# A change to a kernel

A Trainium2 kernel in Tile for eight cores. Each change is traced through the code before it is run; then its result is given, and at the end why.

## The inputs

From the reference program:

~~~python
D_MODEL = 1024
BATCH = 1
SEQ = 512
DEPTH = 2
CHUNK = 64
Q_BLOCK = 128
N_BUCKETS = 32
MAX_DISTANCE = 128
EPS = 1e-6
A_HEADS = D_MODEL // 256
A_QK_DIM = 64
A_V_DIM = 2 * A_QK_DIM
A_WIDTH = A_HEADS * A_V_DIM
CONV_CH = D_MODEL // 2
CONV_WIDTH = 31
EVEN_IN = 3 * A_WIDTH + 2 * CONV_CH
GLA_HEADS = 4
GLA_KEY = D_MODEL // 2
GLA_VAL = D_MODEL
GLA_DK = GLA_KEY // GLA_HEADS
GLA_DV = GLA_VAL // GLA_HEADS
GATE_RANK = 16
GATE_TAU = 16.0
ODD_IN = 2 * GLA_KEY + 2 * GLA_VAL + GATE_RANK
PEER_HEADS = 8
N_KEYS = 128
N_EXPERTS = N_KEYS * N_KEYS
PEER_TOPK = 16
PEER_KEY_DIM = 256
PEER_HALF = PEER_KEY_DIM // 2
TOKEN_BLOCK = 128
kernel_name = "hybrid_diffattn_conformer_gla_peer"
_drawn_inputs = setup_float32
def setup_float32(seed: int = 0) -> dict:
    key = jax.random.key(0)
    ks = iter(jax.random.split(key, 32))
    f32 = jnp.float32
    n_even = (DEPTH + 1) // 2
    n_odd = DEPTH // 2
    def nrm(shape, scale):
        return jax.random.normal(next(ks), shape, f32) * scale
    def gain(shape):
        return 1.0 + nrm(shape, 0.02)
    return {
        "x": nrm((BATCH, SEQ, D_MODEL), 1.0),
        "rel_bias": nrm((N_BUCKETS, A_HEADS), 0.1),
        "ln_mix": gain((DEPTH, D_MODEL)),
        "ln_ffn": gain((DEPTH, D_MODEL)),
        "even_w_in": nrm((n_even, D_MODEL, EVEN_IN), D_MODEL ** -0.5),
        "lam_q1": nrm((n_even, A_QK_DIM), 0.1),
        "lam_k1": nrm((n_even, A_QK_DIM), 0.1),
        "lam_q2": nrm((n_even, A_QK_DIM), 0.1),
        "lam_k2": nrm((n_even, A_QK_DIM), 0.1),
        "subln_g": gain((n_even, A_V_DIM)),
        "conv_w": nrm((n_even, CONV_WIDTH, CONV_CH), CONV_WIDTH ** -0.5),
        "conv_b": nrm((n_even, CONV_CH), 0.02),
        "conv_ln_g": gain((n_even, CONV_CH)),
        "conv_ln_b": nrm((n_even, CONV_CH), 0.02),
        "even_w_out": nrm((n_even, A_WIDTH + CONV_CH, D_MODEL), (A_WIDTH + CONV_CH) ** -0.5),
        "odd_w_in": nrm((n_odd, D_MODEL, ODD_IN), D_MODEL ** -0.5),
        "w_gate2": nrm((n_odd, GATE_RANK, GLA_KEY), GATE_RANK ** -0.5),
        "b_gate2": nrm((n_odd, GLA_KEY), 0.1),
        "gla_norm_g": gain((n_odd, GLA_DV)),
        "odd_w_out": nrm((n_odd, GLA_VAL, D_MODEL), GLA_VAL ** -0.5),
        "peer_w_query": nrm((DEPTH, D_MODEL, PEER_HEADS * PEER_KEY_DIM), D_MODEL ** -0.5),
        "peer_sub_keys": nrm((DEPTH, PEER_HEADS, 2, N_KEYS, PEER_HALF), PEER_HALF ** -0.5),
        "peer_u": nrm((DEPTH, N_EXPERTS, D_MODEL), D_MODEL ** -0.5),
        "peer_v": nrm((DEPTH, N_EXPERTS, D_MODEL), 0.25),
        "ln_final": gain((D_MODEL,)),
    }
def setup_float32(seed=0):
    import zlib
    import numpy as np
    out = dict(_drawn_inputs(seed))
    spreads = {}
    factors = {'lam_q1': 63.302,
     'conv_ln_g': 2.825,
     'conv_ln_b': 3.035,
     'gla_norm_g': 14.551,
     'ln_final': 8.117,
     'ln_ffn': 3.034,
     'subln_g': 2.951}
    for name, (base, spread) in spreads.items():
        noise = np.random.default_rng([zlib.crc32(name.encode()), seed]).standard_normal(out[name].shape)
        drawn = base * np.exp(spread * noise) if base else spread * noise
        out[name] = __import__('jax').numpy.asarray(drawn.astype(out[name].dtype))
    for name, factor in factors.items():
        out[name] = (out[name] * factor).astype(out[name].dtype)
    return out
def setup_inputs():
    return {k: jnp.asarray(v).astype(jnp.bfloat16) for k, v in setup_float32(0).items()}
~~~

## The kernel

This version passes the check below. Parts that the changes do not touch are left out, as marked.

~~~python
import math
import numpy as np
from concourse import bass, mybir
F32 = mybir.dt.float32
F16 = mybir.dt.float16
BF16 = mybir.dt.bfloat16
I32 = mybir.dt.int32
ACT = mybir.ActivationFunctionType
OP = mybir.AluOpType
AX = mybir.AxisListType
RG = [list(range(8))]
C8 = ("core_a", "core_b", "hbm")
C4 = ("core_a", "core_b")
NG = 2
T = 512
GT = T // NG
D = 1024
# ... lines 18 to 28 left out
def _bucket(rel):
    nb, me = 16, 8
    ret = np.where(rel > 0, nb, 0)
    n = np.abs(rel)
    nf = np.maximum(n, 1).astype(np.float32)
    large = me + (np.log(nf / np.float32(me)) / np.float32(math.log(16.0)) * np.float32(nb - me)).astype(np.int32)
    large = np.minimum(large, nb - 1)
    return ret + np.where(n < me, n, large)
# ... lines 37 to 39 left out
        self.pe, self.dve, self.act, self.lat, self.at = pe, dve, act, lat, at
class _Stream:
    def __init__(self, gen, after=(), t0=0.0, prio=0.0):
        self.gen, self.t0, self.prio = gen, t0, prio
        self.after = [a if isinstance(a, tuple) else (a, 0.0) for a in after]
# ... lines 45 to 47 left out
class _Clock(dict):
    def dma(self, nbytes):
        self["dma"] = max(self["dma"], self["now"] + 1.0) + max(nbytes / 345e3, 0.36)
        return self["dma"] + 1.0
def _weave(streams, clk):
    streams = sorted(streams, key=lambda s: s.prio)
    while True:
        best = []
        for s in streams:
            if s.done or any(not a.done for a, _ in s.after):
                continue
            if not s.started:
                s.started = True
                s.ready = max([s.t0] + [a.ready + lag for a, lag in s.after])
                s.cost = next(s.gen)
            c = s.cost
            start = max(s.ready, c.at)
            for r in ("pe", "dve", "act"):
                if getattr(c, r):
                    start = max(start, clk[r])
                    break
            best.append((start, s))
# ... lines 70 to 72 left out
        lo = min(b[0] for b in best)
        start, s = next(b for b in best if b[0] <= lo + 0.25)
        c = s.cost
        t = clk["now"] = start
        if c.pe:
            t = clk["pe"] = max(t, clk["pe"]) + c.pe
        e = t
        for r in ("dve", "act"):
            w = getattr(c, r)
            if w:
                clk[r] = max(t, clk[r]) + w
                e = max(e, clk[r])
# ... lines 85 to 89 left out
C = _Step
def kernel(tc, ins, outs):
    nc = tc.nc
    V, S, P, G, SY = nc.vector, nc.scalar, nc.tensor, nc.gpsimd, nc.sync
    ET = mybir.EngineType
    clk = _Clock(pe=0.0, dve=0.0, act=0.0, dma=0.0, now=0.0)
    AT = {}
    pid = SY.partition_id()
    p64 = SY.snap(pid * 64)
    p128 = SY.snap(pid * 128)
    hd = SY.snap((pid // 2) * 128)
    from contextlib import ExitStack
    with ExitStack() as es:
# ... lines 103 to 109 stand in the diff
        es.enter_context(tc.manual_schedule(engines={ET.PE, ET.Activation, ET.DVE, ET.SP}))
        def coll(out_ap, in_ap, stream, **kw):
            with tc.collective(replica_groups=RG, shared_outs=[out_ap], sems=1, stream=stream) as cc:
                (recv,) = cc.sems
                n = cc.remote_dma_broadcast_einops(out_ap, in_ap, remote_sem=recv, **kw)
                cc.wait_inc(recv, n, acquire=[out_ap])
        def bmm(ps):
# ... lines 117 to 119 left out
        def const(arr, dt, name, pool=cst, tag=None):
            t = pool.tile(list(arr.shape), dt, name=name, **({"tag": tag} if tag else {}))
            d = nc.inline_tensor(np.ascontiguousarray(arr), name=name + "_c")
            SY.dma_start(t[:], d[:])
            return t
        eye = np.eye(128, dtype=np.float32)
        x_nat = one.tile([128, 4, D], BF16, name="x_nat", tag="t8")
        xv = ins["x"][0].rearrange("(t p) d -> p t d", p=128)
        SY.dma_start(x_nat[:, 0:2, :], xv[:, 0:2, :])
        AT["x0"] = clk.dma(2 ** 19)
        w_in = ins["even_w_in"][0].rearrange("(k p) c -> p k c", p=128)
        wa0 = one.tile([128, 8, 384], BF16, name="wa0", tag="wab")
        gp = one.tile([81, 128], F16, name="gp")
        gpb = gp[:].bitcast(BF16)
        V.memset(gp[:], 0.0)
        id16 = const(eye.astype(np.float16), F16, "id16")
        cvw = ins["conv_w"][0]
        SY.dma_start(gpb[0:16, :], ins["ln_mix"].rearrange("l (k p) -> (l k) p", p=128))
        SY.dma_start(gpb[64:79, :], cvw[0:30, :].rearrange("(k o) c -> k (o c)", o=2))
        SY.dma_start(gpb[79:80, 0:64], cvw[30:31, :])
# ... lines 140 to 145 stand in the diff
                         ins[n][0].rearrange("(r c) -> r c", c=64).unsqueeze(1).broadcast_to([8, 2, 64]))
# ... lines 147 to 167 stand in the diff
        g_ffn = [gn[:, 16:24], gn[:, 24:32]]
        g_fin = gn[:, 32:40]
        g_sub = gn[:, 40:41]
        g_gla = gn[:, 41:43]
        lngh = gn[:, 43:51]
# ... lines 173 to 179 stand in the diff
        ones16 = cst.tile([128, 128], BF16, name="ones16")
        V.memset(ones16[:], 1.0)
        onesc = cst.tile([128, 128], F16, name="onesc")
        V.memset(onesc[:], 1.0 / 1024.0)
        onescb = cst.tile([128, 128], BF16, name="onescb")
        V.memset(onescb[:], 1.0 / 1024.0)
        qT = one.tile([128, T], F16, name="qT", tag="qT")
# ... lines 187 to 192 left out
        wg2 = cst.tile([32, 128], BF16, name="wg2")
        V.memset(wg2[:], 0.0)
        za = one.tile([32, GT], F16, name="za")
        V.memset(za[:], 1.0)
        V.tensor_copy(idb[:], id16[:])
        wo0 = one.tile([128, 8, D], BF16, name="wo0", tag="wo")
        nlam = cst.tile([128, 1], F32, name="nlam")
        bt = cst.tile([128, 512], F16, name="bt")
        diag = one.tile([128, 16, 128], BF16, name="diag", tag="sxy")
        hT = [one.tile([128, 8, GT], F16, name=f"hT{g}", tag=f"ag{g}") for g in range(NG)]
        XT = [one.tile([128, 8, 32], F32, name=f"XT{g}") for g in range(NG)]
        state = one.tile([128, 128], F32, name="state")
        iota4 = cst.tile([128, 128, 4], F16, name="iota4")
        iotn = cst.tile([128, 128], I32, name="iotn")
        tri_t = cst.tile([128, 128], F16, name="tri")
        cind_t = cst.tile([128, 2], F16, name="cind")
        skT = one.tile([128, 16, 128], BF16, name="skT")
        WQ, VT, UT, WB, WO1 = [None], [None], [None], [None], [None]
        RA, XN, AG, RQ, JF, GR, CO, RV = ([None] * NG for _ in range(8))
        def rsqrt(x, y, a, b):
            w = x.shape[-1] / 960.0
            st = C(dve=0.07 + w, lat=0.1)
            yield st
            V.tensor_scalar(a.bitcast(I32), x.bitcast(I32), 1, None, OP.logical_shift_right)
            yield st
            V.tensor_scalar(y.bitcast(I32), a.bitcast(I32), -1.0, float(0x5F3759DF), OP.mult, OP.add)
            for _ in range(2):
                yield st
                V.tensor_tensor(b, y, x, OP.mult)
                yield st
                V.scalar_tensor_tensor(b, b, -0.5, y, OP.mult, OP.mult)
                yield st
                V.scalar_tensor_tensor(y, b, 1.5, y, OP.add, OP.mult)
        ss0 = cst.tile([128, 4], F32, name="ss0")
        r0t = [cst.tile([128, 3, 2], F32, name=f"r0t{g}") for g in range(NG)]
        def rsq_act(y, ps, scale):
            S.activation(y, ps, ACT.Ln, scale=scale, bias=epst[0:ps.shape[0], :])
            S.activation(y, y, ACT.Exp, scale=-0.5)
        LNEXP = "natural_log_exp_and_others"
        def st_vec():
            yield C(pe=0.1, dve=0.2, at=AT["gp"])
            tp = ptp.tile([128, 8, 128], BF16, name="tpg", tag="tp")
            P.transpose(tp[:, 0, 0:81], gpb[:, :], idb[0:81, 0:81])
            V.tensor_copy(gn[:], tp[:, 0, 0:81])
            yield C()
# ... lines 238 to 245 stand in the diff
            V.tensor_scalar_mul(gn[:, 43:59], gn[:, 43:59], 0.5)
            lamp = one.tile([128, 2, 64], F32, name="lamp", tag="bo0")
            V.tensor_tensor(lamp[:], lamt[:, 0:4:2, :], lamt[:, 1:4:2, :], OP.mult)
            lams = cst.tile([128, 2], F32, name="lams")
            V.tensor_reduce(lams[:], lamp[:], AX.X, OP.add)
            lame = cst.tile([128, 2], F32, name="lame")
            S.activation(lame[:], lams[:], ACT.Exp)
# ... lines 253 to 264 stand in the diff
            V.tensor_scalar(s, s, 1.0 / D, EPS, OP.mult, OP.add)
            yield from rsqrt(s, r[:, 0, :], r[:, 1, :], r[:, 2, :])
            for j in range(2):
                yield C(dve=0.4)
                tt = 2 * g + j
                xs = two.tile([128, D], F16, name="xs", tag="ohA")
                V.tensor_scalar(xs[:], x_nat[:, tt, :], r[:, 0, j:j + 1], None, OP.mult)
                yield C(pe=0.8, dve=0.0 if j else 0.6, act=0.9 if j else 0.0, lat=0.2)
                tp = ptp.tile([128, 8, 128], F16, name="tpx", tag="tp")
                for k in range(8):
                    P.transpose(tp[:, k, :], xs[:, k * 128:(k + 1) * 128], id16[:])
                if j:
                    S.copy(hT[g][:, :, j * 128:j * 128 + 128], tp[:])
# ... lines 278 to 286 stand in the diff
                P.matmul(fps[:, 0:hi - lo], rbb[:], oh_t[:, lo:hi], start=True, stop=True)
                S.copy(frow[:, lo:hi], fps[:, 0:hi - lo])
# ... lines 289 to 317 stand in the diff
            c0 = g * GT
            yield C(pe=1.05, dve=0.33, act=0.26)
            ps = bmm("a")
            for k in range(8):
                P.matmul(ps[:, 0:256], wa[:, k, 0:128], h[:, k, :], start=k == 0, stop=k == 7)
            V.tensor_scalar_mul(qT[0:64, c0:c0 + GT], ps[0:64, 0:256], 0.125)
            S.copy(kT[0:64, c0:c0 + GT], ps[64:128, 0:256])
            yield C(pe=1.05, dve=0.8, act=0.3)
            ps = bmm("a")
            for k in range(8):
                P.matmul(ps[:, 0:256], wa[:, k, 128:256], h[:, k, :], start=k == 0, stop=k == 7)
            th = one.tile([64, GT], F32, name="th", tag="gt")
            S.activation(th[:], ps[64:128, 0:256], ACT.Tanh, scale=0.5)
            V.tensor_scalar(th[:], th[:], 0.5, 0.5, OP.mult, OP.add)
            V.tensor_tensor(ub[0:64, 30 + c0:30 + c0 + GT], ps[0:64, 0:256], th[:], OP.mult)
            V.tensor_copy(ub[64:128, 29 + c0:29 + c0 + GT], ub[0:64, 30 + c0:30 + c0 + GT])
            yield C(pe=1.05, act=0.3)
            ps = bmm("a")
            for j in range(2):
                for k in range(8):
                    P.matmul(ps[:, j * 128:(j + 1) * 128], h[:, k, j * 128:(j + 1) * 128], wa[:, k, 256:384],
                             start=k == 0, stop=k == 7)
            S.copy(vv[:, 2 * g:2 * g + 2, :], ps[:, 0:256].rearrange("p (j c) -> p j c", j=2))
        SA = [one.tile([128, 8, 64], F16, name=f"sndA{g}", tag=f"snd{g}") for g in range(NG)]
        def st_ac(g):
            c0 = g * GT
            yield C(pe=2.1, act=0.4)
            ps = bmm("a")
# ... lines 346 to 351 stand in the diff
            w = nk / 960.0
            yield C(pe=0.4, dve=0.07 + w, lat=0.1)
# ... lines 354 to 363 stand in the diff
            rz = two.tile([128, 1], F32, name="rz")
            V.reciprocal(rz[:], zz[:])
            V.tensor_scalar(pe[:, 0:nk], pe[:, 0:nk], rz[:], None, OP.mult)
            yield C(pe=0.1 * (j + 1), act=0.1 + w, lat=0.1)
# ... lines 368 to 374 stand in the diff
            for b in range(j + 1):
                P.matmul(po[:, 0:128], vv[:, b, :], pT[:, b, :], start=b == 0, stop=b == j)
            S.copy(SA[g][:, jl * 4:jl * 4 + 4, 0:32], po[:, 0:128].rearrange("p (s t) -> p s t", t=32))
        def st_ax(g):
            yield C(lat=3.0)
            rcv = one.tile([128, 8, 64], F16, name=f"rcvA{g}", tag=f"rcvA{g}")
            RA[g] = rcv
            coll(rcv[:], SA[g][:], f"g{g}", rearrange="R p S c -> S p R c")
        def rs_tiles(g, n):
            t = [one.tile([128, n], F32, name=f"rs{k}{g}_{n}", tag=f"rs{k}{g}_{n}") for k in range(4)]
            return [u[:] for u in t]
        def norm(g, gn_, out_dt, act=True):
            x = XT[g]
            if act:
                S.preload_act_table_set(LNEXP)
            yield C(act=0.3, dve=0.35)
            sq = one.tile([128, 8, 32], BF16, name=f"nsq{g}", tag=f"sq{g}")
            S.activation(sq[:], x[:], ACT.Square)
            xg = one.tile([128, 8, 32], F32, name=f"nxg{g}", tag=f"xg{g}")
            V.tensor_tensor(xg[:], x[:], gn_.unsqueeze(2).broadcast_to([128, 8, 32]), OP.mult)
            m, y, a, b = rs_tiles(g, 32)
            if act:
                yield C(pe=0.22, act=0.3, lat=0.5)
            else:
                yield C(pe=0.22, dve=0.1, lat=0.3)
            ps = bsm(g, "n")
            for k in range(8):
                P.matmul(ps[:, 0:32], ones16[:], sq[:, k, :], start=k == 0, stop=k == 7)
            if act:
                rsq_act(y, ps[:, 0:32], 1.0 / D)
            else:
                V.tensor_scalar(m, ps[:, 0:32], 1.0 / D, EPS, OP.mult, OP.add)
                yield from rsqrt(m, y, a, b)
            yield C(dve=0.34, lat=0.1)
            xn = one.tile([128, 8, 32], out_dt, name=f"xn{g}", tag=f"xn{g}")
            V.tensor_tensor(xn[:], xg[:], y.unsqueeze(1).broadcast_to([128, 8, 32]), OP.mult)
            XN[g] = xn
        def gather(g, kmajor=False):
            ag = one.tile([128, 8, 8, 32], F16, name=f"ag{g}", tag=f"ag{g}")
            AG[g] = ag
            xn = XN[g]
# ... lines 416 to 428 left out
        def st_b1(g):
# ... lines 430 to 442 left out
            yield from rsqrt(m, y, a, b)
            yield C(dve=0.26, lat=0.1)
            ca = one.tile([128, 4, 32], F16, name=f"bca{g}", tag=f"bca{g}")
            V.scalar_tensor_tensor(ca[:].rearrange("p h t -> p (h t)"), ov, g_sub, y, OP.mult, OP.mult)
            CA[g] = ca
        CA, CC = [None] * NG, [None] * NG
        def st_b2(g):
# ... lines 450 to 453 left out
            for k in range(8):
                P.matmul(pm[:, 0:32], onesc[:], rcv[:, k, 32:64], start=k == 0, stop=k == 7)
# ... lines 456 to 462 left out
            S.activation(csq[:], cen[:], ACT.Square)
            yield C(pe=0.13, dve=0.1, lat=0.3)
            pv = bsm(g, "b")
            for k in range(8):
                P.matmul(pv[:, 0:32], onescb[:], csq[:, k, :], start=k == 0, stop=k == 7)
            m, y, a, b = rs_tiles(g, 32)
            V.tensor_scalar_add(m, pv[:, 0:32], EPS)
            yield C(dve=0.34)
            V.tensor_tensor(cen[:], cen[:], lngh.unsqueeze(2).broadcast_to([128, 8, 32]), OP.mult)
            yield from rsqrt(m, y, a, b)
            yield C(dve=0.34, lat=0.1)
            V.tensor_tensor(cen[:], cen[:], y.unsqueeze(1).broadcast_to([128, 8, 32]), OP.mult)
            yield C(dve=0.34, lat=0.1)
            V.tensor_tensor(cen[:], cen[:], lnbh.unsqueeze(2).broadcast_to([128, 8, 32]), OP.add)
            yield C(act=0.3, lat=0.1)
            tn = one.tile([128, 8, 32], F32, name=f"ctn{g}", tag=f"xg{g}")
            S.activation(tn[:], cen[:], ACT.Tanh)
            yield C(dve=0.4, lat=0.1)
            cc = one.tile([128, 4, 32], F16, name=f"bcc{g}", tag=f"bcc{g}")
            for i in range(2):
                q = slice(64 * i, 64 * i + 64)
                V.scalar_tensor_tensor(cc[q, :, :], tn[q, i:8:2, :], 1.0, cen[q, i:8:2, :], OP.add, OP.mult)
# ... lines 485 to 539 stand in the diff
            xn = XN[g]
            q = one.tile([128, 16, 32], F16, name=f"rq{g}", tag="kT" if g else "qT")
            RQ[g] = q
            for h in range(2):
# ... lines 544 to 550 stand in the diff
            q = RQ[g]
            yield C(pe=0.45, dve=0.6, lat=0.1)
            sc = bsm(g, "sc")
            for h in range(8):
                for p in range(2):
                    s = (h % 2) * 2 + p
                    P.matmul(sc[32 * (h // 2):32 * (h // 2) + 32, s * 128:(s + 1) * 128], q[:, 2 * h + p, :],
                             skT[:, 2 * h + p, :], start=True, stop=True)
            sxy = one.tile([128, 2, 4, 128], F32, name="sxy", tag="sxy")
            sx = sxy[:, 0]
# ... lines 561 to 563 left out
            sy = sxy[:, 1]
# ... lines 565 to 575 left out
            yield from top16([v16[:, s // 2, s % 2, :] for s in range(4)], [sx[:, s, :] for s in range(4)],
# ... lines 577 to 582 left out
            def grid(src, dst):
                o = 0
                for a, n, b in SEG:
                    V.tensor_tensor(dst[:, :, o:o + n * b].rearrange("p h (a b) -> p h a b", b=b),
                                    src[:, :, 0, a:a + n].unsqueeze(3).broadcast_to([128, 2, n, b]),
                                    src[:, :, 1, 0:b].unsqueeze(2).broadcast_to([128, 2, n, b]), OP.add)
# ... lines 589 to 607 left out
            V.tensor_scalar(ctmp[:], e[:], -1.0, 1.0, OP.mult, OP.add)
            V.reciprocal(ctmp[:], ctmp[:])
            V.scalar_tensor_tensor(e[:], e[:], 1.0, ctmp[:], OP.add, OP.mult)
            for h in hs:
                V.scalar_tensor_tensor(e[:, h, :], cand[:, h, :], c16[:, h, 15:16], e[:, h, :], OP.is_ge, OP.mult)
            yield C(dve=0.6)
            z = one.tile([128, 2], F32, name="z")
            V.scalar_tensor_tensor(code[:], e[:], 1000.0, code[:], OP.mult, OP.add)
            V.tensor_tensor(ctmp[:], e[:], e[:], OP.mult)
            V.tensor_reduce(z[:], ctmp[:], AX.X, OP.add)
            m16 = one.tile([128, 32], F32, name="m16")
            yield from top16([m16[:, h * 16:h * 16 + 16] for h in hs], [code[:, h, :] for h in hs],
# ... lines 620 to 626 left out
            V.tensor_scalar(rzb[:], rz[:].unsqueeze(2).broadcast_to([128, 2, 16]), 1e-6, None, OP.mult)
# ... lines 628 to 640 left out
            V.tensor_tensor(gu[:], gu[:], gu[:], OP.mult)
            V.tensor_tensor(jf[:, 2, :], gu[:], zT[:], OP.mult)
        def st_rg(g):
            jf = JF[g]
            def tb(i, lo, n):
                return jf[:, i, lo * 4:(lo + n) * 4].rearrange("p (b t) -> p b t", t=4).unsqueeze(2).broadcast_to([128, n, 128, 4])
            gs = one.tile([128, 8, 16, 32], F16, name="gs", tag="t8")
# ... lines 648 to 654 stand in the diff
                V.tensor_tensor(B[:], B[:], tb(2, b0, 2), OP.mult)
                yield C(pe=0.9, act=0.96, lat=-0.96)
                for b in range(2):
                    pg = bsm(g, "g")
                    for t in range(4):
                        P.matmul(pg[:, t * 128:(t + 1) * 128], B[:, b, :, t], A[:, b, :, t], start=True, stop=True)
                    t0 = (b0 + b) * 4
                    S.copy(gs[:, :, :, t0:t0 + 4].rearrange("p s i t -> p t (s i)"), pg[:].rearrange("p (t c) -> p t c", t=4))
            yield C(lat=4.5)
            gr = one.tile([128, 8, 16, 32], F16, name=f"gr{g}", tag=f"gr{g}")
            GR[g] = gr
            coll(gr[:].rearrange("p r i t -> p r (i t)"), gs[:].rearrange("p r i t -> p r (i t)"), f"g{g}",
                 rearrange="R p S c -> S p R c")
        def st_u(g):
            ut, ag = UT[0], AG[g]
            co = one.tile([128, 16, GT], F16, name=f"co{g}", tag=f"co{g}")
            CO[g] = co
            for i0 in range(0, 16, 2):
                ps = bmm("u")
                for i in range(2):
                    yield C(pe=1.05, act=0.48 if i else 0.0, lat=-0.48 if i else 0.0)
                    for k in range(8):
# ... lines 677 to 700 stand in the diff
            coll(rcv[:].rearrange("p r k t -> p r (k t)"), snd[:].rearrange("p r k t -> p r (k t)"), f"g{g}",
                 rearrange="R p S c -> S p R c")
        def reduce(g):
            yield C(pe=1.05, dve=0.34, lat=0.2)
            rcv = RV[g]
            ps = bsm(g, "r")
            for r in range(8):
                P.matmul(ps[:, 0:256], id16[:], rcv[:, r, :, :].rearrange("p k t -> p (k t)"), start=r == 0, stop=r == 7)
            V.tensor_tensor(XT[g][:], ps[:, 0:256].rearrange("p (k t) -> p k t", t=32), XT[g][:], OP.add)
        def st_lg():
            yield C()
            clk.dma(2 ** 21)
            w2 = ins["odd_w_in"][0].rearrange("(k p) c -> p k c", p=128)
            wb = one.tile([128, 8, 528], BF16, name="wb", tag="wab")
            WB[0] = wb
            SY.dma_start(wb[:, :, 0:128], w2[:, :, bass.ds(hd, 128)])
            SY.dma_start(wb[:, :, 128:256], w2[:, :, bass.ds(512 + hd, 128)])
            SY.dma_start(wb[:, :, 256:384], w2[:, :, bass.ds(1024 + p128, 128)])
            SY.dma_start(wb[:, :, 384:512], w2[:, :, bass.ds(2048 + p128, 128)])
            SY.dma_start(wb[:, :, 512:528], w2[:, :, 3072:3088])
            SY.dma_start(wg2[0:16, :], ins["w_gate2"][0])
            SY.dma_start(wg2[16:17, :], ins["b_gate2"][:, :])
            tri = np.zeros((128, 128), np.float32)
            cind = np.zeros((128, 2), np.float32)
# ... lines 725 to 728 left out
            for t, arr, n in ((tri_t, tri, "tri"), (cind_t, cind, "cind")):
                d = nc.inline_tensor(arr.astype(np.float16), name=n + "_c")
                SY.dma_start(t[:], d[:])
        def st_lw():
            yield C()
            clk.dma(2 ** 21)
            wo1 = one.tile([128, 8, D], BF16, name="wo1", tag="wo")
            WO1[0] = wo1
            SY.dma_start(wo1[:], ins["odd_w_out"][0].rearrange("(k p) c -> p k c", p=128))
        def st_c1(g):
            yield from reduce(g)
            yield from norm(g, g_mix[1], F16, g == 0)
# ... lines 741 to 743 left out
        def st_g(g):
# ... lines 745 to 814 left out
            snd = one.tile([128, 8, 48], F32, name=f"sndG{g}", tag=f"snd{g}")
# ... lines 816 to 821 left out
            P.matmul(pss[:, 0:256], ones16[:], osq[:], start=True, stop=True)
            V.tensor_copy(snd[:, :, 16:48], pss[:, 0:256].rearrange("p (s t) -> p s t", t=32))
            rcv = one.tile([128, 8, 48], F32, name=f"rcvG{g}", tag=f"rcvA{g}")
            RG_[g] = rcv
            coll(rcv[:], snd[:], f"g{g}", rearrange="R p S c -> S p R c")
        def st_h(g):
# ... lines 828 to 832 left out
            V.tensor_tensor(m.rearrange("p (h t) -> p h t", t=32), ssv[:, 0:8:2, :], ssv[:, 1:8:2, :], OP.add)
            yield C(dve=0.2, lat=0.1)
            V.tensor_scalar(m, m, 1.0 / 256, EPS, OP.mult, OP.add)
            yield from rsqrt(m, y, a, b)
            yield C(dve=0.5, lat=0.1)
            cat = one.tile([128, 8, 32], F16, name=f"hcat{g}", tag=f"sq{g}")
            for i in range(2):
                V.scalar_tensor_tensor(cat[:, i:8:2, :], og[:, i:8:2, :], g_gla[:, i:i + 1],
                                       y.rearrange("p (h t) -> p h t", t=32), OP.mult, OP.mult)
            yield from w_out(g, WO1[0], [cat[:, i, :] for i in range(8)])
            yield from norm(g, g_ffn[1], F16, g == 0)
            yield C(lat=0.2)
            gather(g)
        YA = [None] * NG
        def st_f(g):
            yield from reduce(g)
            yield from norm(g, g_fin, F16)
            y = XN[g]
            yield C(pe=0.9, act=0.9)
            tp = ptp.tile([128, 8, 128], F16, name="tpy", tag="tp")
            for k in range(8):
                P.transpose(tp[0:32, k, :], y[:, k, :], id16[:])
            yo = two.tile([32, D], BF16, name="yo", tag="ohA")
            S.copy(yo[:], tp[0:32, :, :].rearrange("p k d -> p (k d)"))
            ya = one.tile([32, 8, D], BF16, name=f"ya{g}", tag="wo" if g else "utq")
            coll(ya[:], yo[:], f"g{g}", repeat="R t d -> S t R d")
            SY.dma_start(outs[0][0, g * GT:(g + 1) * GT, :].rearrange("(r t) d -> t r d", t=32), ya[:])
        def K(gen, *after, t0=0.0, prio=0.0):
            s = _Stream(gen, after, t0, prio)
            streams.append(s)
# ... lines 863 to 870 stand in the diff
        own = K(st_own(), bias, ap[1], prio=2)
        late = K(st_late(), bias, ap[1], prio=2)
        ax = [K(st_ax(g), *as_[g], ac[g]) for g in range(2)]
# ... lines 874 to 901 stand in the diff
        _weave(streams, clk)
~~~

## The check

Each version is built for the chip and then run in the instruction-level simulator with its race detector on. The run must end, and the outputs must be finite and agree with the reference within bounds. A version can fail by a data race, a semaphore race, a deadlock, NaN or inf, wrong values, a read of memory that it has not written, or a refusal by the build. The simulator fills memory that was never written with NaN and refuses most reads of bytes that still belong to an earlier tile. Tile gives a tile its slot at its first write; tiles of one tag take their slots in the order in which the code first writes them, while other ready work may be reordered; a deadlock over slots is found when the kernel is built.

## Change 1, to the kernel above

~~~diff
--- before.py
+++ after.py
@@ -103,7 +103,6 @@
         cst = es.enter_context(tc.tile_pool(name="cst", bufs=1))
         one = es.enter_context(tc.tile_pool(name="one", bufs=1))
         two = es.enter_context(tc.tile_pool(name="two", bufs=2))
-        stg = es.enter_context(tc.tile_pool(name="stg", bufs=3))
         pmm = es.enter_context(tc.tile_pool(name="pmm", bufs=2, space=bass.MemoryType.PSUM))
         ptp = es.enter_context(tc.tile_pool(name="ptp", bufs=2, space=bass.MemoryType.PSUM))
         psm = es.enter_context(tc.tile_pool(name="psm", bufs=2, space=bass.MemoryType.PSUM))
@@ -140,6 +139,11 @@
         SY.dma_start(gpb[80:81, :].rearrange("r (i c) -> r i c", i=2), ins["conv_b"][0:1, :].unsqueeze(1).broadcast_to([1, 2, 64]))
         SY.dma_start(x_nat[:, 2:4, :], xv[:, 2:4, :])
         AT["x1"] = clk.dma(2 ** 19) + 1.0
+        oh = np.zeros((32, 640), np.float32)
+        oh[_bucket(np.arange(640) - 511), np.arange(640)] = 1.0
+        rb = cst.tile([32, 1], BF16, name="rb")
+        SY.dma_start(rb[:], ins["rel_bias"][:, :])
+        oh_t = const(oh.astype(np.float16), F16, "oh", two, "ohB2")
         for n in ("conv_ln_g", "conv_ln_b"):
             r0 = 43 if n == "conv_ln_g" else 51
             SY.dma_start(gpb[r0:r0 + 8, :].rearrange("r (i c) -> r i c", i=2),
@@ -147,21 +151,19 @@
         SY.dma_start(gpb[16:32, :], ins["ln_ffn"].rearrange("l (k p) -> (l k) p", p=128))
         for r0, src, n in ((32, ins["ln_final"][:], 8), (40, ins["subln_g"][0], 1), (41, ins["gla_norm_g"][0], 2)):
             SY.dma_start(gpb[r0:r0 + n, :], src.rearrange("(k p) -> k p", p=128))
-        AT["gp"] = 8.0
+        AT["gp"] = 7.5
+        AT["rb"] = 6.0
         SY.dma_start(wa0[:, :, 0:64], w_in[:, :, bass.ds(p64, 64)])
         SY.dma_start(wa0[:, :, 64:128], w_in[:, :, bass.ds(512 + p64, 64)])
         SY.dma_start(wa0[:, :, 128:192], w_in[:, :, bass.ds(1536 + p64, 64)])
         SY.dma_start(wa0[:, :, 192:256], w_in[:, :, bass.ds(2048 + p64, 64)])
         SY.dma_start(wa0[:, :, 256:384], w_in[:, :, bass.ds(1024 + hd, 128)])
-        clk["dma"] = 12.0
         AT["wa"] = 13.0
         i2 = const(np.tile(np.concatenate([np.eye(64), np.eye(64)], 0), (1, 2)).astype(np.float16), F16, "i2")
-        oh = np.zeros((32, 640), np.float32)
-        oh[_bucket(np.arange(640) - 511), np.arange(640)] = 1.0
-        oh_t = const(oh.astype(np.float16), F16, "oh", one, "gr0")
-        rb = cst.tile([32, 1], BF16, name="rb")
-        SY.dma_start(rb[:], ins["rel_bias"][:, :])
         wa = one.tile([128, 8, 384], F16, name="wa", tag="co0")
+        xo = one.tile([32, 2, D], BF16, name="xo", tag="gr0")
+        for g in range(NG):
+            SY.dma_start(xo[:, g, :], ins["x"][0, bass.ds(SY.snap(pid * 32 + g * GT), 32), :])
         clk["dma"] = 13.5
         gn = cst.tile([128, 81], F32, name="gn")
         g_mix = [gn[:, 0:8], gn[:, 8:16]]
@@ -173,7 +175,6 @@
         lnbh = gn[:, 51:59]
         cbf = gn[:, 80:81]
         lamt = cst.tile([128, 4, 64], BF16, name="lamt")
-        xo = []
         idb = cst.tile([128, 128], BF16, name="idb")
         epst = cst.tile([128, 1], F32, name="epst")
         V.memset(epst[:], EPS)
@@ -238,8 +239,11 @@
             G.tensor_tensor(diag[:], i2[:].unsqueeze(1).broadcast_to([128, 16, 128]),
                             gn[:, 64:80].unsqueeze(2).broadcast_to([128, 16, 128]), OP.mult)
             for k in range(8):
-                yield C(act=0.36, at=AT["wa"])
-                S.activation(wa[:, k, :], wa0[:, k, :], ACT.Copy, scale=g_mix[0][:, k:k + 1])
+                yield C(act=0.5 * (k % 2), dve=0.0 if k % 2 else 0.25, at=AT["wa"])
+                if k % 2:
+                    S.activation(wa[:, k, :], wa0[:, k, :], ACT.Copy, scale=g_mix[0][:, k:k + 1])
+                else:
+                    V.tensor_scalar(wa[:, k, :], wa0[:, k, :], g_mix[0][:, k:k + 1], None, OP.mult)
         def st_late():
             yield C(dve=1.0, act=0.2)
             V.tensor_scalar_mul(gn[:, 40:41], gn[:, 40:41], 1.0 - (0.8 - 0.6))
@@ -253,12 +257,15 @@
             V.tensor_tensor(nlam[:], lame[:, 1:2], lame[:, 0:1], OP.subtract)
             V.tensor_scalar_add(nlam[:], nlam[:], -(0.8 - 0.6))
         def st_m(g):
-            yield C(act=1.1, dve=1.2, at=AT[f"x{g}"])
-            junk = two.tile([128, D], BF16, name="junk", tag="ohA")
-            S.activation(junk[:], x_nat[:, 2 * g, :], ACT.Square, accum_out=ss0[:, 2 * g:2 * g + 1])
-            junk = two.tile([128, D], BF16, name="junk", tag="ohA")
-            V.tensor_tensor_reduce(junk[:], x_nat[:, 2 * g + 1, :], x_nat[:, 2 * g + 1, :], 1.0, 0.0, OP.mult, OP.add,
-                                   accum_out=ss0[:, 2 * g + 1:2 * g + 2])
+            yield C(act=1.1 + g, dve=1.2 * (1 - g), at=AT[f"x{g}"])
+            for j in range(2):
+                tt = 2 * g + j
+                junk = one.tile([128, D], BF16, name="junk", tag=f"wv{tt}")
+                if tt == 1:
+                    V.tensor_tensor_reduce(junk[:], x_nat[:, tt, :], x_nat[:, tt, :], 1.0, 0.0, OP.mult, OP.add,
+                                           accum_out=ss0[:, tt:tt + 1])
+                else:
+                    S.activation(junk[:], x_nat[:, tt, :], ACT.Square, accum_out=ss0[:, tt:tt + 1])
             s = ss0[:, 2 * g:2 * g + 2]
             r = r0t[g]
             yield C(dve=0.1, lat=0.1)
@@ -278,9 +285,10 @@
                 else:
                     V.tensor_copy(hT[g][:, :, j * 128:j * 128 + 128], tp[:])
         def st_bias():
-            yield C(pe=0.6, act=0.8)
+            yield C(act=0.2, at=AT["rb"])
             rbb = cst.tile([32, 128], F16, name="rbb")
             S.copy(rbb[:], rb[:].broadcast_to([32, 128]))
+            yield C(pe=0.6, act=0.7)
             frow = one.tile([128, 640], F16, name="frow", tag="gr1")
             for i, (lo, hi) in enumerate(((0, 512), (512, 640))):
                 fps = bsm(i, "f")
@@ -289,29 +297,23 @@
             skew = nc.dram_tensor("skew", [129 * 641], F16)
             SY.dma_start(skew[0:128 * 641].rearrange("(p n) -> p n", n=641)[:, 0:640], frow[:])
             SY.dma_start(bt[:], skew[0:128 * 640].rearrange("(p n) -> p n", n=640)[:, 127:639])
-            SY.dma_start(wo0[:], ins["even_w_out"][0].rearrange("(k p) c -> p k c", p=128))
-            clk.dma(2 ** 21)
-            yield C()
-            for g in range(NG):
-                xg = one.tile([32, D], BF16, name=f"xo{g}", tag="ohB" if g else "xo0")
-                SY.dma_start(xg[:], ins["x"][0, bass.ds(SY.snap(pid * 32 + g * GT), 32), :])
-                xo.append(xg)
+            load_u0()
             for i, k in enumerate(["lam_q1", "lam_k1", "lam_q2", "lam_k2"]):
                 SY.dma_start(lamt[:, i, :], ins[k][0:1, :].broadcast_to([128, 64]))
-            load_wq(0)
+            SY.dma_start(wo0[:], ins["even_w_out"][0].rearrange("(k p) c -> p k c", p=128))
+            clk.dma(2 ** 21 + 2 ** 19)
             for t, arr in ((iota4, np.broadcast_to(np.arange(128, dtype=np.float16)[None, :, None], (128, 128, 4))),
                            (iotn, np.broadcast_to(np.arange(128, dtype=np.int32)[None, :], (128, 128)))):
                 d = nc.inline_tensor(np.ascontiguousarray(arr), name=("ia" if t is iota4 else "ib") + "_c")
                 SY.dma_start(t[:], d[:])
-            clk.dma(2 ** 18)
-            yield C(dve=0.1, lat=4)
+            yield C(dve=0.1, at=18)
             V.memset(bt[0:64, 448:512], -60000.0)
         def st_own():
             for g in range(NG):
                 yield C(pe=0.3, act=0.4)
                 tp = ptp.tile([128, 8, 128], BF16, name="tpo", tag="tp")
                 for k in range(8):
-                    P.transpose(tp[:, k, 0:32], xo[g][:, k * 128:(k + 1) * 128], idb[0:32, 0:32])
+                    P.transpose(tp[:, k, 0:32], xo[:, g, k * 128:(k + 1) * 128], idb[0:32, 0:32])
                 S.copy(XT[g][:], tp[:, :, 0:32])
         def st_ap(g):
             h = hT[g]
@@ -346,6 +348,7 @@
             for kk in range(16):
                 P.matmul(ps[:, 0:256], diag[:, kk, :], ub[:, c0 + 2 * kk:c0 + 2 * kk + GT], start=kk == 0, stop=kk == 15)
             S.activation(SA[g][:, :, 32:64], ps[:, 0:256].rearrange("p (s t) -> p s t", t=32), ACT.Identity, bias=cbf)
+        PP = [one.tile([128, 4, 512], F16, name="pp", tag="sndV")]
         def st_as(g, jl):
             j = 2 * g + jl
             nk = 128 * (j + 1)
@@ -354,10 +357,11 @@
             ps = bsm(jl, "s")
             P.matmul(ps[:, 0:nk], qT[:, j * 128:(j + 1) * 128], kT[:, 0:nk], start=True, stop=False)
             P.matmul(ps[:, 0:nk], id16[:], bt[:, 512 - nk:512], start=False, stop=True)
+            pp = PP[0][:, 2 * jl:2 * jl + 2, :]
             nm = two.tile([128, 1], F32, name="nm")
             V.tensor_reduce(nm[:], ps[:, 0:nk], AX.X, OP.max, negate=True)
             yield C(act=0.1 + w, lat=0.1)
-            pe = two.tile([128, 512], F16, name="pe")
+            pe = pp[:, 0, :]
             zz = two.tile([128, 1], F32, name="zz")
             S.activation(pe[:, 0:nk], ps[:, 0:nk], ACT.Exp, bias=nm[:], accum_out=zz[:])
             yield C(dve=0.35, lat=0.1)
@@ -368,7 +372,7 @@
             tp = ptp.tile([128, 4, 128], F16, name="tpp", tag="tp")
             for b in range(j + 1):
                 P.transpose(tp[:, b, :], pe[:, b * 128:(b + 1) * 128], id16[:])
-            pT = two.tile([128, 4, 128], F16, name="pT")
+            pT = pp[:, 1, :].rearrange("p (b q) -> p b q", b=4)
             S.copy(pT[:, 0:j + 1, :], tp[:, 0:j + 1, :])
             yield C(pe=0.1 * (j + 1), act=0.2)
             po = bsm(jl, "o")
@@ -485,55 +489,72 @@
             CC[g] = cc
         def st_b3(g):
             yield from w_out(g, wo0, [CA[g][:, i, :] for i in range(4)] + [CC[g][:, i, :] for i in range(4)])
-            yield from norm(g, g_ffn[0], F16)
+            yield from norm(g, g_ffn[0], F16, False)
             yield C(lat=0.2)
             gather(g)
         SEG = ((0, 1, 16), (1, 1, 8), (2, 2, 5), (4, 4, 3), (8, 8, 1))
         NCAND = sum(n * b for _, n, b in SEG)
-        def load_wq(l, ks=range(4)):
+        def load_wq(l, ks=range(8)):
             wv = ins["peer_w_query"][l].rearrange("(k p) c -> p k c", p=128)
             if ks[0] == 0:
                 WQ[0] = []
             for k in ks:
-                wq = one.tile([128, 2, 2048], BF16, name="wq", tag=f"wv{k}")
-                SY.dma_start(wq[:], wv[:, 2 * k:2 * k + 2, :])
-                AT["wq"] = clk.dma(2 ** 20)
+                wq = one.tile([128, 2048], BF16, name="wq", tag=f"wv{k}")
+                SY.dma_start(wq[:], wv[:, k, :])
                 WQ[0].append(wq)
-        def st_ut(l):
-            uts = one.tile([128, 8, 2048], BF16, name="ut", tag="utq")
-            UT[0] = uts
-            src = [(ins["peer_sub_keys"][l, 4 * b:4 * b + 4].rearrange("h s n d -> n (h s) d"), skT[:, b * 8:b * 8 + 8, :])
-                   for b in range(2)]
-            src += [(ins["peer_u"][l, i * 128:(i + 1) * 128, :].rearrange("n (k d) -> n k d", k=8),
-                     uts[:, :, i * 128:(i + 1) * 128]) for i in range(16)]
-            st = []
-            def load(i):
-                u = stg.tile([128, 8, 128], BF16, name="ust")
-                SY.dma_start(u[:], src[i][0])
-                st.append((u, clk.dma(2 ** 18)))
+                AT["wq"] = clk.dma(2 ** 19)
+        SRC, SK = [None] * 16, [None]
+        def load_u(l, i0, n, tag):
+            u = one.tile([128, n, D], BF16, name="ust", tag=tag)
+            for i in range(0, n, 2):
+                SY.dma_start(u[:, i:i + 2, :], ins["peer_u"][l, (i0 + i) * 128:(i0 + i + 2) * 128, :].rearrange("(i p) d -> p i d", p=128))
+                a = clk.dma(2 ** 19)
+                for j in range(i, i + 2):
+                    SRC[i0 + j] = (u[:, j, :], a)
+        def load_sk(l):
+            sk = one.tile([128, 16, 128], BF16, name="sk")
+            SY.dma_start(sk[:], ins["peer_sub_keys"][l].rearrange("h s n d -> n (h s) d"))
+            SK[0] = (sk, clk.dma(2 ** 20))
+        def load_u0():
+            for i in range(8):
+                load_u(0, 2 * i, 2, f"wv{i}")
+            load_sk(0)
+        def st_load1(part):
             yield C()
-            for i in range(3):
-                load(i)
-            for i in range(18):
-                dve = clk["act"] > clk["dve"] + 1.0
-                yield C(pe=0.6, act=0.0 if dve else 0.9, dve=0.6 if dve else 0.0, lat=-0.6, at=st[i][1])
-                tp = ptp.tile([128, 8, 128], BF16, name="tpu", tag="tp")
-                for k in range(8):
-                    P.transpose(tp[:, k, :], st[i][0][:, k, :], idb[:])
-                if dve:
-                    V.tensor_copy(src[i][1], tp[:])
-                else:
-                    S.copy(src[i][1], tp[:])
-                if i + 3 < 18:
-                    load(i + 3)
+            if part == 0:
+                load_sk(1)
+            load_u(1, 4 * part, 4, "co0" if part % 2 else "t8")
+        def transposes(dst, src, at):
+            dve = clk["act"] > clk["dve"] + 1.0
+            yield C(pe=0.6, act=0.0 if dve else 0.9, dve=0.6 if dve else 0.0, lat=-0.6, at=at)
+            tp = ptp.tile([128, 8, 128], BF16, name="tpu", tag="tp")
+            for k in range(8):
+                P.transpose(tp[:, k, :], src[:, k * 128:(k + 1) * 128], idb[:])
+            if dve:
+                V.tensor_copy(dst, tp[:])
+            else:
+                S.copy(dst, tp[:])
+        def st_ut(l, lo=0, hi=16):
+            if lo == 0:
+                UT[0] = one.tile([128, 8, 2048], BF16, name="ut", tag="utq")
+            for i in range(lo, hi):
+                yield from transposes(UT[0][:, :, i * 128:(i + 1) * 128], *SRC[i])
+        def st_sk():
+            for b in range(2):
+                sk, at = SK[0]
+                yield from transposes(skT[:, b * 8:b * 8 + 8, :], sk[:, b * 8:b * 8 + 8, :].rearrange("p s d -> p (s d)"), at)
+        def st_lq(l):
+            yield C()
+            load_wq(l)
         def st_lv(l):
             yield C()
             pv = ins["peer_v"][l].rearrange("(i p) c -> p i c", p=128)
             VT[0] = []
-            for k in range(4):
-                v = one.tile([128, 16, 256], BF16, name="vt", tag=f"wv{k}")
-                SY.dma_start(v[:], pv[:, :, k * 256:(k + 1) * 256])
-                VT[0].append((v, clk.dma(2 ** 20)))
+            for k in range(8):
+                v = one.tile([128, 8, 256], BF16, name="vt", tag=f"wv{k}")
+                h = k % 2
+                SY.dma_start(v[:], pv[:, 8 * h:8 * h + 8, (k // 2) * 256:(k // 2) * 256 + 256])
+                VT[0].append((v, clk.dma(2 ** 19)))
         def st_rq(g):
             pq = bsm(g, "q")
             wq = WQ[0]
@@ -544,7 +565,7 @@
                 yield C(pe=1.75, act=0.3, lat=0.1, at=AT["wq"])
                 for c in range(8 * h, 8 * h + 8):
                     for k in range(8):
-                        P.matmul(pq[:, c * 32:(c + 1) * 32], wq[k // 2][:, k % 2, c * 128:(c + 1) * 128], xn[:, k, :],
+                        P.matmul(pq[:, c * 32:(c + 1) * 32], wq[k][:, c * 128:(c + 1) * 128], xn[:, k, :],
                                  start=k == 0, stop=k == 7)
                 S.copy(q[:, 8 * h:8 * h + 8, :], pq[:, 256 * h:256 * h + 256].rearrange("p (c t) -> p c t", t=32))
         def st_rs(g):
@@ -648,7 +669,7 @@
             for b0 in range(0, 8, 2):
                 yield C(dve=1.8, lat=0.2)
                 A = two.tile([128, 2, 128, 4], F16, name="ohA", tag="ohA")
-                B = one.tile([128, 2, 128, 4], F16, name="ohB", tag="ohB")
+                B = two.tile([128, 2, 128, 4], F16, name="ohB", tag="ohB2")
                 io = iota4[:].unsqueeze(1).broadcast_to([128, 2, 128, 4])
                 V.tensor_tensor(A[:], io, tb(0, b0, 2), OP.is_equal)
                 V.tensor_tensor(B[:], io, tb(1, b0, 2), OP.is_equal)
@@ -677,24 +698,26 @@
                         P.matmul(ps[:, i * 256:(i + 1) * 256], ut[:, k, (i0 + i) * 128:(i0 + i + 1) * 128], ag[:, :, k, :],
                                  start=k == 0, stop=k == 7)
                 S.activation(co[:, i0:i0 + 2, :], ps[:].rearrange("p (i t) -> p i t", i=2), ACT.Gelu_apprx_tanh)
+        def st_gate(g):
+            co, gr = CO[g], GR[g]
+            for i in range(0, 16, 2):
+                yield C(dve=0.6)
+                cv = co[:, i:i + 2, :].rearrange("p i (r t) -> p i r t", t=32)
+                V.tensor_tensor(cv, cv, gr[:, :, i:i + 2, :].rearrange("p r i t -> p i r t"), OP.mult)
         def st_v(g, nxt=None):
-            co, gr = CO[g], GR[g]
-            for i in range(0, 16, 4):
-                yield C(dve=1.1)
-                cv = co[:, i:i + 4, :].rearrange("p i (r t) -> p i r t", t=32)
-                V.tensor_tensor(cv, cv, gr[:, :, i:i + 4, :].rearrange("p r i t -> p i r t"), OP.mult)
-            snd = one.tile([128, 8, 8, 32], F16, name="sndV", tag="sxy")
+            co = CO[g]
+            snd = one.tile([128, 8, 8, 32], F16, name="sndV", tag="sndV")
             for k0 in range(0, 8, 2):
                 ps = bmm("v")
                 for kk in range(2):
                     for h in range(2):
-                        yield C(pe=1.05, at=VT[0][k0 // 2][1])
+                        yield C(pe=1.05, at=VT[0][k0 + h][1])
                         for i in range(8 * h, 8 * h + 8):
-                            P.matmul(ps[:, kk * 256:(kk + 1) * 256], VT[0][k0 // 2][0][:, i, kk * 128:(kk + 1) * 128], co[:, i, :],
+                            P.matmul(ps[:, kk * 256:(kk + 1) * 256], VT[0][k0 + h][0][:, i - 8 * h, kk * 128:(kk + 1) * 128], co[:, i, :],
                                      start=i == 0, stop=i == 15)
                 S.copy(snd[:, :, k0:k0 + 2, :].rearrange("p s k t -> p k s t"), ps[:].rearrange("p (k s t) -> p k s t", k=2, t=32))
                 if nxt is not None:
-                    load_wq(nxt, [k0 // 2])
+                    load_wq(nxt, [k0, k0 + 1])
             yield C(lat=4.0)
             rcv = one.tile([128, 8, 8, 32], F16, name=f"rcvV{g}", tag=f"gr{g}")
             RV[g] = rcv
@@ -863,8 +886,8 @@
             return s
         streams = []
         m = [K(st_m(0), prio=0.1), K(st_m(1), prio=0.3)]
-        vec = K(st_vec())
-        bias = K(st_bias(), vec, t0=13.5, prio=0.2)
+        vec = K(st_vec(), prio=0.25)
+        bias = K(st_bias(), prio=0.2)
         ap = [K(st_ap(g), m[g], vec, prio=0.4 + g) for g in range(2)]
         as_ = [[K(st_as(g, jl), *ap[:g + 1], bias, t0=17, prio=0.5 + g) for jl in range(2)] for g in range(2)]
         ac = [K(st_ac(g), *ap[:g + 1], t0=14, prio=0.6 + g) for g in range(2)]
@@ -874,28 +897,38 @@
         b1 = [K(st_b1(g), ax[g], late, own, prio=2 + g) for g in range(2)]
         b2 = [K(st_b2(g), ax[g], late, own, prio=2 + g) for g in range(2)]
         b3 = [K(st_b3(g), b1[g], b2[g], prio=2 + g) for g in range(2)]
-        ut = K(st_ut(0), bias, ac[1], *as_[1], prio=5)
+        ut = K(st_ut(0), bias, prio=5)
+        sk = K(st_sk(), bias, prio=5)
+        lq = K(st_lq(0), ut, prio=0)
         vprev = []
         for l in range(2):
-            rq = [K(st_rq(g), b3[g], ut, prio=4) for g in range(2)]
-            rs = [K(st_rs(0), rq[0], *vprev, prio=5)]
+            rq = [K(st_rq(g), b3[g], lq, prio=4) for g in range(2)]
+            rs = [K(st_rs(0), rq[0], sk, prio=5)]
             rg = [K(st_rg(0), rs[0], prio=5)]
-            rs.append(K(st_rs(1), rq[1], rs[0], *vprev, prio=6))
+            rs.append(K(st_rs(1), rq[1], rs[0], prio=6))
             rg.append(K(st_rg(1), rs[1], rg[0], prio=6))
             lv = K(st_lv(l), rq[0], rq[1], prio=4)
             u = [K(st_u(g), (b3[g], 3.0), ut, prio=8 + g) for g in range(2)]
             if l == 0:
                 lg = K(st_lg(), ap[0], ap[1], lv, prio=4)
                 lw = K(st_lw(), b3[0], b3[1], lg, prio=4)
-            v = [K(st_v(0), u[0], rg[0], lv, rs[1], prio=7)]
-            v.append(K(st_v(1, 1 if l == 0 else None), u[1], rg[1], v[0], prio=7.5))
+            gate = [K(st_gate(g), u[g], rg[g], prio=5.5 + g) for g in range(2)]
+            v = [K(st_v(0), gate[0], lv, prio=7)]
+            v.append(K(st_v(1, 1 if l == 0 else None), gate[1], v[0], prio=7.5))
             if l == 0:
-                ut = K(st_ut(1), u[0], u[1], rs[0], rs[1], rg[1], prio=10)
+                ld = [K(st_load1(0), (rg[1], 4.0), rs[1], prio=4)]
+                ld.append(K(st_load1(1), v[0], ld[0], prio=4))
+                uts = []
+                for i in range(4):
+                    uts.append(K(st_ut(1, 4 * i, 4 * i + 4), u[0], u[1], ld[i], *uts[-1:], prio=10))
+                    if i < 2:
+                        ld.append(K(st_load1(i + 2), uts[i], ld[i + 1], prio=4))
+                sk = K(st_sk(), ld[0], rs[0], rs[1], prio=9)
+                ut, lq = uts[3], v[1]
                 c1 = [K(st_c1(g), v[g], prio=2 + g) for g in range(2)]
                 gg0 = K(st_g(0), c1[0], lg, prio=2)
                 gg = [gg0, K(st_g(1), c1[1], gg0, prio=3)]
                 b3 = [K(st_h(g), gg[g], lw, prio=2 + g) for g in range(2)]
-                vprev = v
             else:
                 for g in range(2):
                     K(st_f(g), v[g], prio=2 + g)
~~~

### Trace

1. Diff in order.
   - Pool `stg` is removed.
   - `oh`, `rb` and `oh_t` move earlier; `oh_t` goes to pool `two`, tag `ohB2`. `AT["gp"]` becomes 7.5 and `AT["rb"]` 6.0.
   - `xo` becomes one [32,2,D] tile in tag `gr0`, loaded up front.
   - `wa` scaling is split between ACT and DVE.
   - `st_m`: `junk` moves from `two`/`ohA` to `one`, tags `wv0`..`wv3`; for g=1 both squares run on ACT.
   - `st_bias`: first step at `AT["rb"]`, then a pe/act step, then `load_u0()`.
   - `PP` (tag `sndV`) replaces `pe` and `pT`.
   - `wq` becomes 8 tiles, `peer_u` is staged in `wv0`..`wv7`, then in `t8`/`co0` for layer 1. `sk` is a new tile, `vt` becomes 8 half tiles, `ohB` goes to `two`.
   - `st_gate` is split from `st_v`.
   - Streams: `bias = K(st_bias(), prio=0.2)` has lost `vec` and `t0=13.5`; new `sk`, `lq`, `ld`, `uts`, `gate`.

2. Early operands. `rb` and `oh_t` are DMA'd before any stream runs, so `rbb` and the two `fps` matmuls (512 and 128 columns, one bank each) read written bytes. `xo` is DMA'd for both g before `st_own`. `rel_bias` to `rb` is the same line moved. The even-k `wa` step is a `tensor_scalar` with an fp32 [128,1] scalar from `gn`, SBUF to SBUF, which is legal on VectorE. These close.

3. Tag `wv2`: which tile is written first, `junk` of `st_m(1)` or `ust` of `load_u0`? `_weave` decides emission order, so the clock is run by hand.
   - `AT["x0"] = clk.dma(2 ** 19)`: max(0, 1.0) + 1.52 = 2.52, returns 3.52.
   - `AT["x1"]`: 2.52 + 1.52 = 4.04, returns 5.04, plus 1.0 = 6.04.
   - `st_m(0)`, prio 0.1, starts at 3.52. ACT is busy to 4.62 and DVE to 4.72. It writes junk `wv0`, `wv1`. Its next step ends at 4.82 and is ready at 4.92; eight `rsqrt` steps of about 0.172 take it to about 6.30.
   - `st_bias`, prio 0.2: first step `C(act=0.2, at=AT["rb"])`, start 6.0.
   - `st_m(1)`, prio 0.3: `C(act=1.1 + g, dve=1.2 * (1 - g), ...)` = act 2.1, start 6.04.

4. The choice is `next(b for b in best if b[0] <= lo + 0.25)` over streams sorted by prio. At lo near 6.0 both 6.0 and 6.04 qualify, so bias wins and emits `S.copy(rbb...)`; ACT clock becomes 6.2. `st_m(1)` now has start max(6.04, 6.2) = 6.2. The second bias step, `C(pe=0.6, act=0.7)`, is judged on its first engine only (the loop breaks after pe). PE is unused: `st_vec` waits for 7.5 and the transposes of `st_m(0)` for about 6.7. Its start is therefore 6.2 plus any default latency. `st_m(0)` may go in between on prio; it then moves to 6.7. Bias (0.2) again beats `st_m(1)` (0.3).

5. Does an unseen line matter? The ready update and the default `lat` of `_Step` are left out. With a default of 0 the starts tie; with anything up to 0.25 the window still takes bias. The code writes `lat=-0.48 if i else 0.0`, which fits a ready time of end plus lat. Only a default above 0.25 would turn the order round.

6. The body after that second yield has no further yield before `load_u0()`: `frow`, two matmuls and copies, the skew DMAs, then `for i in range(8): load_u(0, 2 * i, 2, f"wv{i}")`. So `SY.dma_start(u[:, i:i + 2, :], ...)` writes `ust` into `wv0`..`wv7` in code before `st_m(1)` emits anything. ACT is then at 6.9, and `st_m(1)` emits `S.activation(junk[:], x_nat[:, tt, :], ACT.Square, accum_out=ss0[:, tt:tt + 1])` with `tag=f"wv{tt}"`, tt = 2 and 3.

7. What frees the slot? Pool `one` has bufs=1, so junk in `wv2` must wait until the `ust` tile of `wv2` (`SRC[4]`, `SRC[5]`) is released. Its readers are the PE transposes of `st_ut(0)`, i = 4 and 5. `ut = K(st_ut(0), bias, prio=5)` starts only once bias is done, and bias has one more step, `C(dve=0.1, at=18)`. These transposes are therefore emitted after clock 18.

8. Can they run before the junk? `tc.manual_schedule` names PE, Activation, DVE and SP, so each stream keeps emission order. On PE the `tpx` transposes of `st_m(1)` stand ahead, at about clock 10. They read `xs`, which needs `r`, which needs `s = ss0[:, 2:4]`, which the two blocked activations produce. The cycle is: junk `wv2` on ACT waits for `ust` `wv2` release; release waits for PE transposes 4 and 5; PE waits at `tpx` of g=1; that waits for `ss0` from the junk activation. `wv3` closes the same way. Tags `wv0`/`wv1` are fine, since their junk is written at 3.52, before `load_u0`.

9. Remaining tags, briefly. `co0`: `wa`, then `co0`, then parts 1 and 3; part 1 follows `v[0]`, part 3 follows `uts[1]`, and layer 1 `st_u` waits for `uts[3]`. It closes. `t8`: part 2 against the layer 1 `gs` has no direct dependency from `rg` to `uts[2]`; only the long GLA chain before `rq` keeps them apart. That is likely enough, but it rests on the clock. `sndV`: `PP` has its last reader in `st_as`, long before `snd`.

10. Indices: `VT[0][k0 + h]` holds row half h and columns (k0//2)*256, matching `i - 8 * h`. `wq[k]` holds row block k, which matches `xn[:, k, :]`. `load_wq(nxt, [k0, k0 + 1])` comes after the last matmuls on `vt` k0 and k0+1. `skT` for layer 1 waits on both `rs`. No wrong value is found here.

11. Weighing: the slot cycle on `wv2`/`wv3` comes first and is structural given the emission order; its one soft point is the unseen default latency. The `t8` order is a lesser possibility of the same kind. The forecast is a deadlock over slots found while the kernel is built.

Verdict before the run: it deadlocks (chance of passing: 30 in 100).

### Result

The version deadlocked.

~~~text
concourse.bass_interp.DeadlockException: Deadlock detected!
Tile junk_256 (needed by I-257, InstActivation from kernel.py::268) is waiting for a slot of tag 'wv2' of pool 'one' (bufs=1); all of that tag's slots are held by ust_222.
Tile wq_793 (needed by I-794, InstDMACopy from kernel.py::503) is waiting for a slot of tag 'wv0' of pool 'one' (bufs=1); all of that tag's slots are held by ust_218.
If the tiles on a line above must be live at the same time, raise bufs= for their tag or give some of them another tag.
Core 0, ins I-259, InstActivation from kernel.py::268 deadlocked waiting for instruction I-257, InstActivation from kernel.py::268 to start in instruction I-259
Core 0, ins I-272, InstTensorCopy from kernel.py::284 deadlocked waiting for instruction I-259, InstActivation from kernel.py::268 to start in instruction I-272
Core 0, ins I-273, InstTensorScalarPtr from kernel.py::272 deadlocked waiting for instruction I-259, InstActivation from kernel.py::268 to complete in instruction I-273
Core 0, ins I-273, InstTensorScalarPtr from kernel.py::272 deadlocked waiting for instruction I-257, InstActivation from kernel.py::268 to complete in instruction I-273
Core 0, ins I-274, InstTensorScalarPtr from kernel.py::217 deadlocked waiting for instruction I-257, InstActivation from kernel.py::268 to complete in instruction I-274
Core 0, ins I-274, InstTensorScalarPtr from kernel.py::217 deadlocked waiting for instruction I-273, InstTensorScalarPtr from kernel.py::272 to complete in instruction I-274
Core 0, ins I-274, InstTensorScalarPtr from kernel.py::217 deadlocked waiting for instruction I-259, InstActivation from kernel.py::268 to complete in instruction I-274
Core 0, ins I-275, InstTensorScalarPtr from kernel.py::219 deadlocked waiting for instruction I-274, InstTensorScalarPtr from kernel.py::217 to complete in instruction I-275
[cut]
~~~

## Trying a fix

Steps 3 to 8 found this: junk_256 of I-257 is st_m(1)'s junk for tt = 2, and ust_222 is load_u0's tile in wv2. A repair must keep the junk off tags wv0 to wv3; the printed PP tile has room and no early competitor.

~~~diff
--- before.py
+++ after.py
@@ -261,5 +261,5 @@
             for j in range(2):
                 tt = 2 * g + j
-                junk = one.tile([128, D], BF16, name="junk", tag=f"wv{tt}")
+                junk = PP[0][:, 2 * j:2 * j + 2, :].rearrange("p a b -> p (a b)")
                 if tt == 1:
                     V.tensor_tensor_reduce(junk[:], x_nat[:, tt, :], x_nat[:, tt, :], 1.0, 0.0, OP.mult, OP.add,
~~~

No junk needs a wv slot any more, so the early loads and the squares can be emitted in either order. PP has 2048 columns and each junk takes 1024; its later writes in st_as only wait for finished squares. No space is added. The risks are the float16 view as output, which should be harmless since junk is never read, and a later fault in the layer 1 tags t8, co0 or sndV that this stop hid. Chance of passing: 72 in 100.

The patched version passed the check.

The run confirms that taking the squares' scratch off the `wv` tags ends the deadlock; the patched version was not run on a chip. The patch cures the fault. "must keep the junk off tags wv0 to wv3" is too strong: `wv2` and `wv3` carried it, and by the code holding `load_u0()` until `m[1]` is emitted would also break the ring, though that was not run. "only wait for finished squares" is false: `st_as` writes also wait for earlier readers of `PP`. It gives up separate scratch: the square of tt = 3 waits for that of tt = 1.

## Why change 1 failed

By the check's text a tile gets its slot at its first write; with bufs=1 the next tile of the tag waits until the holder's last use is done. That is fatal when this last use stands, on an engine kept in emission order by `tc.manual_schedule`, behind work that depends on the instruction waiting for the slot. Before the change, `junk` lay in `two` under `ohA`, apart from the `wv` tags, and `st_bias` waited for `vec` and `t0=13.5`.

On a chip. The build stops while the instructions are being ordered, so no program exists and nothing reaches a chip.

The trace in hindsight. Steps 3 to 8 decided it: the clock run that put `load_u0` ahead of `st_m(1)`, then the ring through `ust`, PE, `tpx` and `ss0`.

Step 8's "`wv3` closes the same way" holds by the code, but the run does not show it: the message names `wv2` for the junk and `wv0` for a later `wq`, and I-259 is reported only as held by queue order behind I-257.

Step 6 is false in "ACT is then at 6.9": `_weave` adds the ACT time after the PE time of the same step, so from a start of 6.2 the ACT clock is 6.2 + 0.6 + 0.7 = 7.5. `load_u0()` is still emitted ahead of `st_m(1)`. Step 8's "at about clock 10" for the `tpx` transposes of `st_m(1)` is too early as well: from 7.5 the squares end at 9.6, the sum step and the eight `rsqrt` steps take it to about 11.2, and `xs` to about 11.6. That is still before 18, so the ring stands.

Steps 4 and 5 rested on the left-out default `lat` and ready update; the message's numbering, 222 before 256, settles that order. Step 9's doubt over `t8`, a possible second deadlock, stands in lines that the repair does not touch, and the patched version passed, so there it does not occur.

To carry over. When scratch is moved onto a bufs=1 tag that a prefetch also uses, and the prefetch's start conditions are loosened in the same change, work out which tile is emitted first and whether the holder's last use stands, on its in-order engine, behind work that depends on the instruction waiting for the slot.
